# A change to a kernel

A Trainium2 kernel in raw Bass for eight cores. Each change is traced through the code before it is run; then its result is given, and at the end why.

## The inputs

From the reference program:

~~~python
D_MODEL = 2048
BATCH = 4
SEQ = 2048
DEPTH = 1
CHUNK = 64
Q_BLOCK = 128
SB_HEADS = 8
SB_HEAD_DIM = 128
SB_WIDTH = SB_HEADS * SB_HEAD_DIM
MLA_HEADS = 8
MLA_NOPE_DIM = 128
MLA_ROPE_DIM = 64
MLA_V_DIM = 128
MLA_Q_RANK = 512
MLA_KV_RANK = 256
MLA_QK_DIM = MLA_NOPE_DIM + MLA_ROPE_DIM
MLA_WIDTH = MLA_HEADS * MLA_V_DIM
MIX_WIDTH = SB_WIDTH + MLA_WIDTH
IN_COLS = 3 * SB_WIDTH + MLA_Q_RANK + MLA_KV_RANK + MLA_ROPE_DIM
D_FF = 5632
CONV_WIDTH = 3
ROPE_THETA = 10000.0
EPS = 1e-6
def setup_inputs(seed: int = 0) -> dict:
    key = jax.random.key(seed)
    ks = jax.random.split(key, 20)
    f32 = jnp.float32
    L = DEPTH
    def wt(k, shape, fan_in):
        return jax.random.normal(k, shape, f32) * fan_in ** -0.5
    def gain(k, shape):
        return 1.0 + 0.02 * jax.random.normal(k, shape, f32)
    x = jax.random.normal(ks[0], (BATCH, SEQ, D_MODEL), f32)
    positions = jnp.tile(jnp.arange(SEQ, dtype=jnp.int32)[None, :], (BATCH, 1))
    return {
        "x": x,
        "positions": positions,
        "g_attn_pre": gain(ks[1], (L, D_MODEL)),
        "w_in": wt(ks[2], (L, D_MODEL, IN_COLS), D_MODEL),
        "g_cq": gain(ks[3], (L, MLA_Q_RANK)),
        "w_uq": wt(ks[4], (L, MLA_Q_RANK, MLA_HEADS * MLA_QK_DIM), MLA_Q_RANK),
        "g_ckv": gain(ks[5], (L, MLA_KV_RANK)),
        "w_ukv": wt(ks[6], (L, MLA_KV_RANK, MLA_HEADS * (MLA_NOPE_DIM + MLA_V_DIM)), MLA_KV_RANK),
        "g_out_sb": gain(ks[7], (L, SB_WIDTH)),
        "g_out_mla": gain(ks[8], (L, MLA_WIDTH)),
        "w_o": wt(ks[9], (L, MIX_WIDTH, D_MODEL), MIX_WIDTH),
        "g_attn_post": gain(ks[10], (L, D_MODEL)),
        "g_ffn_pre": gain(ks[11], (L, D_MODEL)),
        "w_up": wt(ks[12], (L, D_MODEL, 2 * D_FF), D_MODEL),
        "conv_w": wt(ks[13], (L, CONV_WIDTH, 2 * D_FF), CONV_WIDTH),
        "conv_b": 0.02 * jax.random.normal(ks[14], (L, 2 * D_FF), f32),
        "w_down": wt(ks[15], (L, D_FF, D_MODEL), D_FF),
        "g_ffn_post": gain(ks[16], (L, D_MODEL)),
    }
~~~

## The kernel

This version passes the check below. Parts that the changes do not touch are left out, as marked.

~~~python
import math
import numpy as np
import ml_dtypes
import concourse.bass as bass
import concourse.mybir as mybir
from concourse.bass_utils import run_bass_kernel_spmd
F32 = mybir.dt.float32
BF16 = mybir.dt.bfloat16
I32 = mybir.dt.int32
AF = mybir.ActivationFunctionType
ALU = mybir.AluOpType
AX = mybir.AxisListType
PI = math.pi
D = 2048
S = 2048
NB = 4
CH = 258
CHP = 264
DFF = 5632
NCT = 44
EPS = 1e-6
NEG = -30000.0
CHUNKS = ([0, 2, 5, 7], [1, 3, 4, 6])
NKB = [4, 8, 12, 16]
GCQ, GCKV, GOSB, GOMLA, GPRE, CB, CW0, CW1, CW2, INVF, PHS, NG = 0, 4, 6, 14, 22, 38, 126, 214, 302, 390, 391, 392
IDB, ONES, NTRI, NCOM = 0, 1, 2, 3
SC_SB = 128 ** -0.5
SC_ML = 192 ** -0.5
NMS = 10
NMM = 14
class Arena:
    def __init__(self, nc, lo, hi):
        self.nc = nc
        self.free = [(lo, hi)]
        self.live = {}
        self.uid = 0
    def alloc(self, name, shape, dtype, top=False):
        bpe = 4 if dtype in (F32, I32) else 2
        n = 1
        for d in shape[1:]:
            n *= d
        size = (n * bpe + 31) // 32 * 32
        order = range(len(self.free) - 1, -1, -1) if top else range(len(self.free))
        for i in order:
            a, b = self.free[i]
            if b - a >= size:
                if top:
                    self.free[i] = (a, b - size)
                    a = b - size
                else:
                    self.free[i] = (a + size, b)
                self.uid += 1
                h = self.nc.alloc_sbuf_tensor_at(f"{name}_{self.uid}", list(shape), dtype, offset=a)
                self.live[name] = (a, size)
                return h
        raise RuntimeError(f"arena OOM for {name} size {size}; free={self.free}")
    def release(self, *names):
        for name in names:
            a, size = self.live.pop(name)
            self.free.append((a, a + size))
        self.free.sort()
        merged = []
        for a, b in self.free:
            if merged and merged[-1][1] == a:
                merged[-1] = (merged[-1][0], b)
            else:
                merged.append((a, b))
        self.free = [(a, b) for a, b in merged if b > a]
def msb_idx(s, kb):
    off = kb - (NKB[s] - 5)
    return None if off < 0 else 5 * (s // 2) + off
def mml_idx(s, kb):
    if s == 0:
        return kb
    off = kb - (NKB[s] - 5)
    return None if off < 0 else 4 + 5 * (s // 2) + off
def build_program():
    nc = bass.Bass("TRN2", target_bir_lowering=False)
    pe, act, dve, pool, sp = nc.tensor, nc.scalar, nc.vector, nc.gpsimd, nc.sync
    def din(name, shape, dtype=F32):
        return nc.dram_tensor(name, list(shape), dtype, kind="ExternalInput")
    x_p = din("x_p", [32, 128, 4, 256])
    x_own = din("x_own", [1024, D])
    x_halo = din("x_halo", [8, D])
    pos_ctx = din("pos_ctx", [1, S], I32)
    wk_d = din("wk_p", [8, 128, 16, 128])
    wv_d = din("wv_p", [4, 128, 16, 256])
    wq_d = din("wq_p", [8, 128, 16, 128])
    wckv_d = din("wckv_p", [128, 16, 256])
    wcq_d = din("wcq_p", [128, 16, 512])
    wkr_d = din("wkr_p", [128, 16, 128])
    wuq_d = din("wuq_p", [8, 128, 4, 256])
    wuk_d = din("wuk_p", [8, 128, 2, 128])
    wuv_d = din("wuv_p", [2, 128, 2, 512])
    w_o = din("w_o", [D, D])
    wup_d = din("wup_p", [NCT, 2, 128, 16, 128])
    wdn_d = din("wdn_p", [4, 11, 128, 4, 512])
    gp_d = din("gp", [128, NG])
    grow = din("grow", [3, D])
    cbf_d = din("cbf", [128, 4, 128], BF16)
    psum_d = din("pairsum", [128, 128])
    msb_d = din("msb", [128, NMS, CHP], BF16)
    mml_d = din("mml", [128, NMM, CHP], BF16)
    hf_d = din("hflag", [128, 8])
    sel_d = din("sel", [128, 8])
    out_d = nc.dram_tensor("out", [1024, D], F32, kind="ExternalOutput")
    x1s_d = nc.dram_tensor("x1s", [1024, D], F32)
    w_o_v = w_o.ap().rearrange("(k p) c -> p k c", p=128)
    def sem(name):
        return nc.alloc_semaphore(name)
    A = nc.alloc_sbuf_tensor
    cbf = A("cbf_s", [128, 4, 128], BF16)
    gp = A("gp_s", [128, NG], F32)
    pairsum = A("pairsum_s", [128, 128], F32)
    eps_t = A("eps_t", [128, 1], F32)
    ssA = A("ssA", [128, 52], F32)
    rsA = A("rsA", [128, 52], F32)
    ssF = A("ssF", [128, 32], F32)
    rsF = A("rsF", [128, 8], F32)
    hf = A("hf_s", [128, 8], F32)
    sel = A("sel_s", [128, 8], F32)
    ssq = A("ssq", [128, 2, 9], F32)
    rso = A("rso", [128, 2, 9], F32)
    psA = nc.alloc_psum_tensor("psA", [128, 4, 512], F32)
    psB = nc.alloc_psum_tensor("psB", [128, 4, 512], F32)
    def PST(i):
        return psA if i < 4 else psB
    def PS(i, lo, hi, p0=0, p1=128):
        return PST(i)[p0:p1, i % 4, lo:hi]
    def PSB(i):
        return PST(i)[:, i % 4, :].bitcast(BF16)
    def PSV(i, dims, off=0):
        return bass.AP(PST(i), (i % 4) * 512 + off, [[2048, 128]] + dims)
    mm = pe.matmul
    s_bar = sem("phase_barrier")
    passed = [0]
    def barrier():
        passed[0] += 1
        for e in (pe, act, dve, pool, sp):
            e.drain().then_inc(s_bar, 1)
            e.wait_ge(s_bar, 5 * passed[0])
    s_hf = sem("hflag_loaded")
    s_gp, s_cbf, s_const, s_cset = sem("gp_loaded"), sem("cbf_loaded"), sem("const_loaded"), sem("const_set")
    AR = Arena(nc, (nc.sbuf_base + 31) // 32 * 32, nc.sbuf_top)
    xT = AR.alloc("xT", [128, 16, S], BF16)
    xO = AR.alloc("xO", [128, 16, 4, CHP], BF16)
    ckvnT = AR.alloc("ckvnT", [128, 2, S], BF16)
    krT = AR.alloc("krT", [128, S], BF16)
    CSo = AR.alloc("CSo", [128, 4, CH], F32)
    wk = AR.alloc("wk", [128, 16, 128], BF16)
    wv = AR.alloc("wv", [128, 16, 256], BF16)
    kT = [AR.alloc("kT0", [128, S], BF16)]
    vv = [AR.alloc("vv0", [128, 16, 256], BF16)]
    wkr = AR.alloc("wkr", [128, 16, 128], BF16)
    wckv = AR.alloc("wckv", [128, 16, 256], BF16)
    NXA = 7
    xa = [AR.alloc(f"xa{i}", [128, 4, 256], F32) for i in range(NXA)]
    sq = [AR.alloc(f"sq{i}", [128, 4, 256], BF16) for i in range(3)]
    rsb = [AR.alloc(f"rsb{i}", [128, 256], F32) for i in range(2)]
    tmpi = AR.alloc("tmpi", [128, 512], I32)
    tang = AR.alloc("tang", [128, 512], F32)
    tflg = AR.alloc("tflg", [128, 512], F32)
    CS = [AR.alloc(f"CS{i}", [128, 512], F32) for i in range(2)]
    krt = AR.alloc("krt", [128, 512], F32)
    sqk = AR.alloc("sqk", [128, 4, CHP], BF16)
    rbk = AR.alloc("rbk", [128, 512], F32)
    s_pos, s_tab, s_sin = sem("pos_loaded"), sem("table_step"), sem("table_sin")
    s_xa = [sem(f"xa_loaded{i}") for i in range(NXA)]
    s_wkr, s_wckv, s_wk, s_wv, s_wq, s_wcq = (sem("wkr_loaded"), sem("wckv_loaded"), sem("wk_loaded"),
                                              sem("wv_loaded"), sem("wq_loaded"), sem("wcq_loaded"))
    s_sq, s_one, s_ln, s_rs, s_nrm = (sem("x_squared"), sem("x_summed"), sem("x_ln"), sem("x_rsqrt"), sem("x_normed"))
    s_ck, s_cks, s_ckl, s_ckll, s_ckr, s_ckn = (sem("ckv_matmul"), sem("ckv_squared"), sem("ckv_summed"), sem("ckv_ln"),
                                                sem("ckv_rsqrt"), sem("ckv_normed"))
    s_kr, s_krt, s_krs, s_krd = sem("kr_matmul"), sem("kr_rotated"), sem("kr_summed"), sem("kr_done")
    s_lo, s_sel, s_cso = sem("own_lower"), sem("own_selected"), sem("own_table")
    s_f0, s_f0e = sem("first_head_matmul"), sem("first_head_evac")
    s_cq, s_cqs, s_cql, s_cqll, s_cqr, s_cqn = (sem("cq_matmul"), sem("cq_squared"), sem("cq_summed"), sem("cq_ln"),
                                                sem("cq_rsqrt"), sem("cq_normed"))
    sp.dma_start(out=gp[:], in_=gp_d.ap()).then_inc(s_gp, 16)
    sp.dma_start(out=tmpi[:], in_=bass.AP(pos_ctx, 0, [[0, 128], [1, 512]])).then_inc(s_pos, 16)
    sp.dma_start(out=cbf[:], in_=cbf_d.ap()).then_inc(s_cbf, 16)
    pool.memset(eps_t[:], EPS).then_inc(s_cset, 1)
    pool.memset(ssA[:], 0.0).then_inc(s_cset, 1)
    pool.memset(rsA[:], 0.0).then_inc(s_cset, 1)
    pool.memset(ssq[:], 0.0).then_inc(s_cset, 1)
    F0 = []
    for n in range(4):
        F0 += [("K", n), ("V", 2 * n), ("V", 2 * n + 1)]
    F0 += [("Q", s) for s in range(4)]
    AR.release(*[f"xa{i}" for i in range(NXA)], "sq0", "sq1", "sq2")
    wcq = AR.alloc("wcq", [128, 16, 512], BF16)
    wq = AR.alloc("wq", [128, 16, 128], BF16)
    qT = [AR.alloc("qT0", [128, 4, CHP], BF16)]
    msk = AR.alloc("msk", [128, NMS, CHP], BF16)
    AR.release("wkr", "wckv")
    cqnT = AR.alloc("cqnT", [128, 4, 4, CHP], BF16)
    s_msk = sem("msb_loaded")
    def a_sp():
        def load(p):
            if p >= NXA:
                sp.wait_ge(s_nrm, p - NXA + 1)
            sp.dma_start(out=xa[p % NXA][:], in_=x_p.ap()[p]).then_inc(s_xa[p % NXA], 16)
        for p in range(4):
            load(p)
        sp.dma_start(out=sel[:], in_=sel_d.ap()).then_inc(s_const, 16)
        sp.dma_start(out=pairsum[:], in_=psum_d.ap()).then_inc(s_const, 16)
        sp.wait_ge(s_tab, 2)
        sp.dma_start(out=tmpi[:], in_=bass.AP(pos_ctx, 512, [[0, 128], [1, 512]])).then_inc(s_pos, 16)
        for p in range(4, 32):
            load(p)
            if p in (15, 23):
                n = p // 8 + 1
                sp.wait_ge(s_tab, 2 * n)
                sp.dma_start(out=tmpi[:], in_=bass.AP(pos_ctx, n * 512, [[0, 128], [1, 512]])).then_inc(s_pos, 16)
        sp.dma_start(out=hf[:], in_=hf_d.ap()).then_inc(s_hf, 16)
        sp.wait_ge(s_nrm, 32)
        sp.wait_ge(s_one, 32)
        sp.dma_start(out=msk[:], in_=msb_d.ap()).then_inc(s_msk, 16)
    def a_pool():
        pool.wait_ge(s_xa[3], 16)
        pool.dma_start(out=wckv[:], in_=wckv_d.ap(), max_dma_last_dim=8192).then_inc(s_wckv, 16)
        pool.dma_start(out=wkr[:], in_=wkr_d.ap(), max_dma_last_dim=8192).then_inc(s_wkr, 16)
        pool.dma_start(out=wk[:], in_=wk_d.ap()[0], max_dma_last_dim=8192).then_inc(s_wk, 16)
        pool.dma_start(out=wv[:], in_=wv_d.ap()[0], max_dma_last_dim=8192).then_inc(s_wv, 16)
        pool.wait_ge(s_nrm, 32)
        pool.wait_ge(s_one, 32)
        pool.dma_start(out=wcq[:], in_=wcq_d.ap(), max_dma_last_dim=8192).then_inc(s_wcq, 16)
        pool.dma_start(out=wq[:], in_=wq_d.ap()[0], max_dma_last_dim=8192).then_inc(s_wq, 16)
        pool.wait_ge(s_f0, F0.index(("K", 3)) + 1)
        pool.dma_start(out=wk[:], in_=wk_d.ap()[1], max_dma_last_dim=8192).then_inc(s_wk, 16)
        pool.wait_ge(s_f0, F0.index(("V", 7)) + 1)
        pool.dma_start(out=wv[:], in_=wv_d.ap()[1], max_dma_last_dim=8192).then_inc(s_wv, 16)
        pool.wait_ge(s_f0, len(F0))
        pool.dma_start(out=wq[:], in_=wq_d.ap()[1], max_dma_last_dim=8192).then_inc(s_wq, 16)
    def f0_parts(u):
        kind, n = F0[u]
        if kind == "K":
            return kT[0][:, n * 512:(n + 1) * 512], PS(6 + u % 2, 0, 512)
        if kind == "V":
            return vv[0][:, 2 * n:2 * n + 2, :], PSV(6 + u % 2, [[256, 2], [1, 256]])
        return qT[0][:, n, 0:CH], PS(6 + u % 2, 0, CH)
    def a_pe():
        def ones(g, q):
            if g >= 8:
                return
            p = 4 * g + q
            pe.wait_ge(s_sq, p + 1)
            if q == 0 and g >= 2:
                pe.wait_ge(s_ln, g - 1)
            for k in range(4):
                r = mm(PS(g % 2, 0, 256), cbf[:, ONES, :], sq[p % 3][:, k, :], start=(q == 0 and k == 0), stop=(q == 3 and k == 3))
            r.then_inc(s_one, 1)
        def first(u):
            kind, n = F0[u]
            if u >= 2:
                pe.wait_ge(s_f0e, u - 1)
            if kind == "K":
                pe.wait_ge(s_wk, 16)
                for k in range(16):
                    r = mm(PS(6 + u % 2, 0, 512), wk[:, k, :], xT[:, k, n * 512:(n + 1) * 512], start=(k == 0), stop=(k == 15))
            elif kind == "V":
                pe.wait_ge(s_wv, 16)
                for h in range(2):
                    for k in range(16):
                        r = mm(PS(6 + u % 2, 256 * h, 256 * h + 256), xT[:, k, (2 * n + h) * 128:(2 * n + h + 1) * 128], wv[:, k, :],
                               start=(k == 0), stop=(k == 15))
            else:
                pe.wait_ge(s_wq, 16)
                pe.wait_ge(s_sel, n + 1)
                for k in range(16):
                    r = mm(PS(6 + u % 2, 0, CH), wq[:, k, :], xO[:, k, n, 0:CH], start=(k == 0), stop=(k == 15))
            r.then_inc(s_f0, 1)
        def ckv(n, j):
            pe.wait_ge(s_wckv, 16)
            pe.wait_ge(s_nrm, 8 * n + 8)
            if n > 0:
                pe.wait_ge(s_ckn, 2 * (n - 1) + j + 1)
            for k in range(16):
                r = mm(PS(2 + j, 0, 512), wckv[:, k, j * 128:(j + 1) * 128], xT[:, k, n * 512:(n + 1) * 512], start=(k == 0), stop=(k == 15))
            r.then_inc(s_ck, 1)
        pe.wait_ge(s_cbf, 16)
        for g in range(2):
            for q in range(4):
                ones(g, q)
        for n in range(4):
            g = 2 * n + 2
            ckv(n, 0)
            ones(g, 0)
            ones(g, 1)
            ckv(n, 1)
            ones(g, 2)
            ones(g, 3)
            pe.wait_ge(s_wkr, 16)
            if n > 0:
                pe.wait_ge(s_krd, n)
            for k in range(16):
                r = mm(PS(5, 0, 512), wkr[:, k, :], xT[:, k, n * 512:(n + 1) * 512], start=(k == 0), stop=(k == 15))
            r.then_inc(s_kr, 1)
            pe.wait_ge(s_cks, 2 * n + 2)
            if n > 0:
                pe.wait_ge(s_ckll, n)
            mm(PS(4, 0, 512), cbf[:, ONES, :], sqk[:, 0:2, :].rearrange("p a b -> p (a b)")[:, 0:512], start=True, stop=False)
            mm(PS(4, 0, 512), cbf[:, ONES, :], sqk[:, 2:4, :].rearrange("p a b -> p (a b)")[:, 0:512], start=False, stop=True).then_inc(s_ckl, 1)
            ones(g + 1, 0)
            first(3 * n)
            ones(g + 1, 1)
            pe.wait_ge(s_const, 32)
            pe.wait_ge(s_krt, n + 1)
            mm(PS(5, 0, 512), pairsum[:], krt[:], start=True, stop=True).then_inc(s_krs, 1)
            first(3 * n + 1)
            ones(g + 1, 2)
            ones(g + 1, 3)
            first(3 * n + 2)
        pe.wait_ge(s_wcq, 16)
        pe.wait_ge(s_ckn, 8)
        pe.wait_ge(s_rs, 8)
        for s in range(4):
            pe.wait_ge(s_sel, s + 1)
            for j in range(4):
                if s > 0:
                    pe.wait_ge(s_cqn, 4 * (s - 1) + j + 1)
                for k in range(16):
                    r = mm(PS(j, 0, CH), wcq[:, k, j * 128:(j + 1) * 128], xO[:, k, s, 0:CH], start=(k == 0), stop=(k == 15))
                r.then_inc(s_cq, 1)
            first(12 + s)
            pe.wait_ge(s_cqs, 4 * (s + 1))
            if s == 0:
                pe.wait_ge(s_ckll, 4)
            else:
                pe.wait_ge(s_cqll, s)
            for j in range(4):
                r = mm(PS(4, 0, CH), cbf[:, ONES, :], sqk[:, j, 0:CH], start=(j == 0), stop=(j == 3))
            r.then_inc(s_cql, 1)
    def a_act():
        def square(g):
            if g >= 8:
                return
            for p in range(4 * g, 4 * g + 4):
                act.wait_ge(s_xa[p % NXA], 16 * (p // NXA + 1))
                if p >= 3:
                    act.wait_ge(s_one, p - 2)
                act.activation(sq[p % 3][:], xa[p % NXA][:], AF.Square).then_inc(s_sq, 1)
        def rsqrt(g):
            if g >= 8:
                return
            act.wait_ge(s_one, 4 * g + 4)
            if g >= 2:
                act.wait_ge(s_nrm, 4 * (g - 1))
            act.activation(rsb[g % 2][:], PS(g % 2, 0, 256), AF.Ln, scale=1.0 / D, bias=eps_t[:]).then_inc(s_ln, 1)
            act.wait_ge(s_ln, g + 1)
            act.activation(rsb[g % 2][:], rsb[g % 2][:], AF.Exp, scale=-0.5).then_inc(s_rs, 1)
        def sine(n):
            if n >= 4:
                return
            act.wait_ge(s_tab, 2 * n + 2)
            if n >= 2:
                act.wait_ge(s_krt, n - 1)
                act.wait_ge(s_cso, n - 1)
            act.activation(CS[n % 2][:], tang[:], AF.Sin).then_inc(s_sin, 1)
        def lower(n):
            act.wait_ge(s_nrm, 8 * n + 8)
            act.activation(xO[:, :, n, 2:CH], xT[:, :, 512 * n:512 * n + 256], AF.Identity, scale=sel[:, 4 + n:5 + n]).then_inc(s_lo, 1)
        def first(u):
            act.wait_ge(s_f0, u + 1)
            dst, src = f0_parts(u)
            if F0[u][0] == "Q":
                act.activation(dst, src, AF.Copy, scale=SC_SB).then_inc(s_f0e, 1)
            else:
                act.activation(dst, src, AF.Copy).then_inc(s_f0e, 1)
        act.wait_ge(s_cset, 4)
        sine(0)
        square(0)
        sine(1)
        rsqrt(0)
        square(1)
        rsqrt(1)
        act.wait_ge(s_const, 32)
        for n in range(4):
            g = 2 * n + 2
            square(g)
            for j in range(2):
                act.wait_ge(s_ck, 2 * n + j + 1)
                if n > 0 and j == 0:
                    act.wait_ge(s_ckl, n)
                act.activation(sqk[:, 2 * j:2 * j + 2, :].rearrange("p a b -> p (a b)")[:, 0:512], PS(2 + j, 0, 512), AF.Square).then_inc(s_cks, 1)
            rsqrt(g)
            lower(n)
            act.wait_ge(s_ckl, n + 1)
            if n > 0:
                act.wait_ge(s_ckn, 2 * n)
            act.activation(rbk[:], PS(4, 0, 512), AF.Ln, scale=1.0 / 256, bias=eps_t[:]).then_inc(s_ckll, 1)
            act.wait_ge(s_ckll, n + 1)
            act.activation(rbk[:], rbk[:], AF.Exp, scale=-0.5).then_inc(s_ckr, 1)
            square(g + 1)
            first(3 * n)
            act.wait_ge(s_krs, n + 1)
            act.activation(krT[:, n * 512:(n + 1) * 512], PS(5, 0, 512), AF.Copy).then_inc(s_krd, 1)
            first(3 * n + 1)
            rsqrt(g + 1)
            first(3 * n + 2)
            sine(n + 2)
        for s in range(4):
            for j in range(4):
                act.wait_ge(s_cq, 4 * s + j + 1)
                if j == 0:
                    act.wait_ge(s_ckl, 4)
                    if s > 0:
                        act.wait_ge(s_cql, s)
                act.activation(sqk[:, j, 0:CH], PS(j, 0, CH), AF.Square).then_inc(s_cqs, 1)
            first(12 + s)
            act.wait_ge(s_cql, s + 1)
            act.wait_ge(s_ckn, 8)
            if s > 0:
                act.wait_ge(s_cqn, 4 * s)
            act.activation(rbk[:, 0:CH], PS(4, 0, CH), AF.Ln, scale=1.0 / 512, bias=eps_t[:]).then_inc(s_cqll, 1)
            act.wait_ge(s_cqll, s + 1)
            act.activation(rbk[:, 0:CH], rbk[:, 0:CH], AF.Exp, scale=-0.5).then_inc(s_cqr, 1)
    s_ds, s_halo = sem("table_dve"), sem("own_halo")
    tstep, hstep = [0], [0]
    def a_dve():
        def table(n):
            def done(ins):
                ins.then_inc(s_ds, 1)
                tstep[0] += 1
                dve.wait_ge(s_ds, tstep[0])
            if n >= 4:
                return
            dve.wait_ge(s_pos, 16 * (n + 1))
            if n > 0:
                dve.wait_ge(s_sin, n)
            dve.tensor_scalar(tang[:], tmpi[:], gp[:, INVF:INVF + 1], gp[:, PHS:PHS + 1], ALU.mult, ALU.add).then_inc(s_ds, 1)
            tstep[0] += 1
            dve.wait_ge(s_ds, tstep[0])
            done(dve.tensor_scalar(tflg[:], tang[:], 1.0 / (2 * PI), None, ALU.mult))
            done(dve.tensor_copy(tmpi[:], tflg[:]))
            dve.tensor_copy(tflg[:], tmpi[:]).then_inc(s_tab, 1)
            dve.wait_ge(s_tab, 2 * n + 1)
            done(dve.scalar_tensor_tensor(tang[:], tflg[:], -2 * PI, tang[:], ALU.mult, ALU.add))
            done(dve.tensor_single_scalar(tflg[:], tang[:], PI, ALU.is_gt))
            done(dve.scalar_tensor_tensor(tang[:], tflg[:], -2 * PI, tang[:], ALU.mult, ALU.add))
            done(dve.tensor_single_scalar(tflg[:], tang[:], -PI, ALU.is_lt))
            dve.scalar_tensor_tensor(tang[:], tflg[:], 2 * PI, tang[:], ALU.mult, ALU.add).then_inc(s_tab, 1)
        def norm(g):
            if g >= 8:
                return
            dve.wait_ge(s_rs, g + 1)
            for p in range(4 * g, 4 * g + 4):
                for i in range(4):
                    k = 4 * (p % 4) + i
                    r = dve.scalar_tensor_tensor(xT[:, k, g * 256:(g + 1) * 256], xa[p % NXA][:, i, :], gp[:, GPRE + k:GPRE + k + 1],
                                                 rsb[g % 2][:], ALU.mult, ALU.mult)
                r.then_inc(s_nrm, 1)
        def select(n):
            u = sel[:, n:n + 1]
            lo = sel[:, 4 + n:5 + n]
            dve.wait_ge(s_nrm, 8 * n + 8)
            if n > 0:
                dve.tensor_scalar(xO[:, :, n, 0:2], xT[:, :, 512 * n - 2:512 * n], lo, None, ALU.mult).then_inc(s_halo, 1)
                dve.tensor_scalar(CSo[:, n, 0:2], CS[(n - 1) % 2][:, 510:512], lo, None, ALU.mult).then_inc(s_halo, 1)
            else:
                dve.memset(xO[:, :, n, 0:2], 0.0).then_inc(s_halo, 1)
                dve.memset(CSo[:, n, 0:2], 0.0).then_inc(s_halo, 1)
            dve.wait_ge(s_sin, n + 1)
            dve.tensor_scalar(CSo[:, n, 2:CH], CS[n % 2][:, 0:256], lo, None, ALU.mult).then_inc(s_halo, 1)
            dve.wait_ge(s_halo, 4 * n + 3)
            dve.scalar_tensor_tensor(xO[:, :, n, 0:2], xT[:, :, 512 * n + 254:512 * n + 256], u, xO[:, :, n, 0:2], ALU.mult, ALU.add).then_inc(s_halo, 1)
            dve.scalar_tensor_tensor(CSo[:, n, 0:2], CS[n % 2][:, 254:256], u, CSo[:, n, 0:2], ALU.mult, ALU.add)
            dve.scalar_tensor_tensor(CSo[:, n, 2:CH], CS[n % 2][:, 256:512], u, CSo[:, n, 2:CH], ALU.mult, ALU.add).then_inc(s_cso, 1)
            dve.wait_ge(s_lo, n + 1)
            dve.scalar_tensor_tensor(xO[:, :, n, 2:CH], xT[:, :, 512 * n + 256:512 * n + 512], u, xO[:, :, n, 2:CH], ALU.mult, ALU.add).then_inc(s_sel, 1)
        dve.wait_ge(s_gp, 16)
        table(0)
        table(1)
        dve.wait_ge(s_const, 32)
        norm(0)
        norm(1)
        for n in range(4):
            g = 2 * n + 2
            norm(g)
            dve.wait_ge(s_kr, n + 1)
            dve.wait_ge(s_sin, n + 1)
            if n > 0:
                dve.wait_ge(s_krs, n)
            dve.tensor_tensor(krt[:], PS(5, 0, 512), CS[n % 2][:], ALU.mult).then_inc(s_krt, 1)
            for j in range(2):
                dve.wait_ge(s_ckr, n + 1)
                dve.scalar_tensor_tensor(ckvnT[:, j, n * 512:(n + 1) * 512], PS(2 + j, 0, 512), gp[:, GCKV + j:GCKV + j + 1], rbk[:],
                                         ALU.mult, ALU.mult).then_inc(s_ckn, 1)
            norm(g + 1)
            select(n)
            table(n + 2)
        for s in range(4):
            dve.wait_ge(s_cqr, s + 1)
            for j in range(4):
                dve.scalar_tensor_tensor(cqnT[:, j, s, 0:CH], PS(j, 0, CH), gp[:, GCQ + j:GCQ + j + 1], rbk[:, 0:CH],
                                         ALU.mult, ALU.mult).then_inc(s_cqn, 1)
    a_sp()
    a_pool()
    a_pe()
    a_act()
    a_dve()
    barrier()
    AR.release("wcq", "rsb0", "rsb1", "tmpi", "tang", "tflg", "CS0", "CS1", "krt", "sqk", "rbk")
    kT.append(AR.alloc("kT1", [128, S], BF16))
    vv.append(AR.alloc("vv1", [128, 16, 256], BF16))
    qT.append(AR.alloc("qT1", [128, 4, CHP], BF16))
    oT_sb = AR.alloc("oT_sb", [128, 8, 4, CH], BF16)
    sqh = AR.alloc("sqh", [128, 4, CH], BF16)
    sqhH = AR.alloc("sqhH", [128, 4, 2], BF16)
    EZ = [AR.alloc(f"EZ{i}", [128, 2, CH], F32) for i in range(2)]
    SPt = [AR.alloc(f"SP{i}", [128, 2, CH], BF16) for i in range(2)]
    EC = AR.alloc("EC", [128, 2, CH], F32)
    Am = [AR.alloc(f"Am{i}", [128, 2, CH], BF16) for i in range(2)]
    ob = AR.alloc("ob", [128, 2, CH], F32)
    chain_a = [(3, kb) for kb in range(15, -1, -1)] + [(0, kb) for kb in range(3, -1, -1)]
    chain_b = [(2, kb) for kb in range(11, -1, -1)] + [(1, kb) for kb in range(7, -1, -1)]
    NT = 160
    def pair_of(t):
        return chain_a[t % 20], chain_b[t % 20]
    def completes(t):
        return [c for c in range(2) if pair_of(t)[c][1] == 0]
    ends = [[0, 0]]
    ncp = [0]
    for t in range(NT):
        ends.append([ends[-1][c] + (c in completes(t)) for c in range(2)])
        ncp.append(ncp[-1] + (t % 20 != 19))
    units = []
    for h in range(8):
        if h < 7:
            units += [(h, "K", n) for n in range(3)]
            if h > 0:
                units += [(h, "SS", h - 1)]
            units += [(h, "K", 3)] + [(h, "Q", n) for n in range(4)]
            if h < 6:
                units += [(h, "V", n) for n in (range(4) if h % 2 == 0 else range(4, 8))]
        else:
            units += [(h, "SS", h - 1)]
    unit_no = {u: i for i, u in enumerate(units)}
    COST = {"K": 0.2133, "Q": 0.1095, "V": 0.1115, "SS": 0.07}
    def unit_len(kind):
        return {"K": 16, "Q": 16, "V": 32, "SS": 9}[kind]
    def unit_sched():
        place = {}
        for h in range(8):
            mine = [u for u in units if u[0] == h]
            total = sum(unit_len(u[1]) * COST[u[1]] for u in mine)
            done = 0.0
            for u in mine:
                for i in range(unit_len(u[1])):
                    done += COST[u[1]]
                    if h == 7:
                        q = 10 + i // 4
                    else:
                        q = min(39, int(done / total * 37.999))
                    place.setdefault(20 * h * 2 + q, []).append((unit_no[u], i))
        return place
    place = unit_sched()
    s_pj, s_pje = sem("proj_matmul"), sem("proj_evac")
    s_z, s_ez, s_spl, s_c, s_cp = sem("z_matmul"), sem("exp_z"), sem("softplus"), sem("cum_matmul"), sem("cum_completed")
    s_ec, s_am, s_f = sem("exp_cum"), sem("weights"), sem("av_matmul")
    s_oc = [sem(f"osb_copied{c}") for c in range(2)]
    s_oe = [sem(f"osb_scaled{c}") for c in range(2)]
    s_oq = [sem(f"osb_squared{c}") for c in range(2)]
    s_oqh = sem("osb_halo_packed")
    def b_pool():
        for h in range(8):
            if h >= 2:
                pool.wait_ge(s_pj, unit_no[(h - 2, "K", 3)] + 1)
                pool.dma_start(out=wk[:], in_=wk_d.ap()[h], max_dma_last_dim=8192).then_inc(s_wk, 16)
                pool.wait_ge(s_pj, unit_no[(h - 2, "Q", 3)] + 1)
                pool.dma_start(out=wq[:], in_=wq_d.ap()[h], max_dma_last_dim=8192).then_inc(s_wq, 16)
                if h % 2 == 1 and h < 7:
                    pool.wait_ge(s_pj, unit_no[(h - 2, "V", 7)] + 1)
                    pool.dma_start(out=wv[:], in_=wv_d.ap()[(h + 1) // 2], max_dma_last_dim=8192).then_inc(s_wv, 16)
    def unit_mm(u, i):
        h, kind, n = units[u]
        b = 6 + u % 2
        if i == 0:
            if u >= 2:
                pe.wait_ge(s_pje, u - 1)
            if kind == "K":
                pe.wait_ge(s_wk, 16 * (h + 2))
            elif kind == "Q":
                pe.wait_ge(s_wq, 16 * (h + 2))
            elif kind == "V":
                pe.wait_ge(s_wv, 16 * (h // 2 + 2))
            else:
                pe.wait_ge(s_oqh, n + 1)
        if kind == "K":
            r = mm(PS(b, 0, 512), wk[:, i, :], xT[:, i, n * 512:(n + 1) * 512], start=(i == 0), stop=(i == 15))
        elif kind == "Q":
            r = mm(PS(b, 0, CH), wq[:, i, :], xO[:, i, n, 0:CH], start=(i == 0), stop=(i == 15))
        elif kind == "V":
            t, k = 2 * n + i // 16, i % 16
            r = mm(PS(b, 256 * (i // 16), 256 * (i // 16) + 256), xT[:, k, t * 128:(t + 1) * 128], wv[:, k, :], start=(k == 0), stop=(k == 15))
        elif i < 8:
            r = mm(PS(b, 2 * i, 2 * i + 2), sqh[:, i // 2, 2 + 128 * (i % 2):130 + 128 * (i % 2)], cbf[:, ONES, 0:2], start=True, stop=True)
        else:
            r = mm(PS(b, 16, 18, 0, 8), sqhH[:].rearrange("p a b -> p (a b)"), cbf[:, ONES, 0:2], start=True, stop=True)
        if i == unit_len(kind) - 1:
            r.then_inc(s_pj, 1)
    def unit_evac(u):
        h, kind, n = units[u]
        b = 6 + u % 2
        dve.wait_ge(s_pj, u + 1)
        if kind == "K":
            dve.wait_ge(s_z, 20 * h)
            dve.tensor_copy(kT[(h + 1) % 2][:, n * 512:(n + 1) * 512], PS(b, 0, 512)).then_inc(s_pje, 1)
        elif kind == "Q":
            dve.wait_ge(s_z, 20 * h)
            dve.tensor_scalar(qT[(h + 1) % 2][:, n, 0:CH], PS(b, 0, CH), SC_SB, None, ALU.mult).then_inc(s_pje, 1)
        elif kind == "V":
            dve.wait_ge(s_f, 20 * (h // 2 * 2))
            dve.tensor_copy(vv[(h // 2 + 1) % 2][:, 2 * n:2 * n + 2, :], PSV(b, [[256, 2], [1, 256]])).then_inc(s_pje, 1)
        else:
            if n > 0:
                dve.wait_ge(s_pje, unit_no[(n, "SS", n - 1)] + 1)
            dve.tensor_tensor(ssq[:, 0, 0:8], PSV(b, [[2, 8]]), ssq[:, 0, 0:8], ALU.add)
            dve.tensor_tensor(ssq[0:8, 0, 8:9], PS(b, 16, 17, 0, 8), ssq[0:8, 0, 8:9], ALU.add).then_inc(s_pje, 1)
    def b_pe():
        def z(t):
            h = t // 20
            if t % 20 == 0 and h > 0:
                last = unit_no[(h - 1, "V", 7 if h % 2 == 0 else 3)] if h < 7 else unit_no[(6, "Q", 3)]
                pe.wait_ge(s_pje, last + 1)
            if t >= 1:
                pe.wait_ge(s_ez, t)
            for c, (s, kb) in enumerate(pair_of(t)):
                mi = msb_idx(s, kb)
                r = mm(PS(c, 0, CH), kT[h % 2][:, kb * 128:(kb + 1) * 128], qT[h % 2][:, s, 0:CH], start=True, stop=(mi is None))
                if mi is not None:
                    r = mm(PS(c, 0, CH), cbf[:, IDB, :], msk[:, mi, 0:CH], start=False, stop=True)
            r.then_inc(s_z, 1)
        def complete(t):
            if t % 20 == 19:
                return
            pe.wait_ge(s_ec, t + 1)
            for c, (s, kb) in enumerate(pair_of(t)):
                if kb > 0:
                    r = mm(PS(2 + c, 0, CH), cbf[:, NCOM, :], SPt[t % 2][:, c, :], start=False, stop=True, skip_group_check=True)
            r.then_inc(s_cp, 1)
        def cumulate(t):
            pe.wait_ge(s_spl, t + 1)
            if t >= 1:
                pe.wait_ge(s_ec, t)
            for c, (s, kb) in enumerate(pair_of(t)):
                r = mm(PS(2 + c, 0, CH), cbf[:, NTRI, :], SPt[t % 2][:, c, :], start=(kb == NKB[s] - 1), stop=True, skip_group_check=True)
            r.then_inc(s_c, 1)
        def weigh(t):
            h = t // 20
            pe.wait_ge(s_am, t + 1)
            for c, (s, kb) in enumerate(pair_of(t)):
                first = kb == NKB[s] - 1
                if first and ends[t][c] > 0:
                    pe.wait_ge(s_oc[c], ends[t][c])
                r = mm(PS(4 + c, 0, CH), vv[h // 2 % 2][:, kb, (h % 2) * 128:(h % 2 + 1) * 128], Am[t % 2][:, c, :],
                       start=first, stop=(kb == 0))
            r.then_inc(s_f, 1)
# ... lines 659 to 705 left out
    def b_dve():
        def finished(q):
            for u, i in place.get(q, []):
                if i == unit_len(units[u][1]) - 1:
                    unit_evac(u)
        for t in range(NT + 3):
# ... lines 712 to 714 left out
            if e >= 0:
# ... lines 716 to 723 left out
                for c in completes(e):
                    dve.wait_ge(s_oc[c], ends[e + 1][c])
                    dve.tensor_scalar(oT_sb[:, e // 20, pair_of(e)[c][0], :], ob[:, c, :], gp[:, GOSB + e // 20:GOSB + e // 20 + 1], None,
                                      ALU.mult).then_inc(s_oe[c], 1)
            i = t - 1
# ... lines 729 to 746 left out
    barrier()
    AR.release("xT", "xO", "wk", "wv", "wq", "kT0", "kT1", "vv0", "vv1", "qT0", "qT1", "msk", "sqh", "sqhH",
               "EZ0", "EZ1", "SP0", "SP1", "EC", "Am0", "Am1", "ob")
    wo = AR.alloc("wo", [128, 16, D], BF16)
# ... lines 751 to 764 left out
    SLOTS = [3, 2, 1, 0]
# ... lines 766 to 784 left out
    def mslot(t):
        s, j = mhead[t % 20]
        return t // 20, s, j, 4 * (t // 20) + SLOTS.index(s)
# ... lines 788 to 794 left out
    def c_sp():
        sp.dma_start(out=mskm[:], in_=mml_d.ap()).then_inc(s_mml, 16)
# ... lines 797 to 834 left out
    def munit_evac(u, b):
# ... lines 836 to 842 left out
        elif kind == "qr":
            dve.tensor_tensor(qr[i][:, n, 0:CH], PS(b, 0, CH), CSo[:, n, :], ALU.mult).then_inc(s_mue, 1)
        elif kind == "kn":
            dve.tensor_copy(kn[i][:, n * 512:(n + 1) * 512], PS(b, 0, 512)).then_inc(s_mue, 1)
# ... lines 847 to 853 left out
    NP = 28
    def pro_bank(u):
        return 4 + u % 4
    def c_pe():
# ... lines 858 to 862 left out
        for t in range(NT + 2):
            if t < NT:
# ... lines 865 to 871 left out
                for e in range(2):
# ... lines 873 to 875 left out
                    mm(PS(b, 0, CH), kn[i][:, kb * 128:(kb + 1) * 128], qn[i][:, s, 0:CH], start=True, stop=False)
                    r = mm(PS(b, 0, CH), krT[:, kb * 128:(kb + 1) * 128], qr[i][:, s, 0:CH], start=False, stop=(mi is None))
                    if mi is not None:
                        r = mm(PS(b, 0, CH), cbf[:, IDB, :], mskm[:, mi, 0:CH], start=False, stop=True)
                r.then_inc(s_s, 1)
# ... lines 881 to 905 left out
    def last_of(t):
        s, j = mhead[t % 20]
        return j == NKB[s] // 2 - 1
# ... lines 909 to 932 left out
    def c_dve():
        for u in range(NP):
            munit_evac(u, pro_bank(u))
        for t in range(NT + 4):
            q = t - 2
            if 0 <= q < NT and last_of(q):
# ... lines 939 to 944 left out
                dve.wait_ge(s_om, c + 1)
                dve.tensor_scalar(oT_ml[:, h, s, :], om[c % 2][:], gp[:, GOMLA + h:GOMLA + h + 1], None, ALU.mult).then_inc(s_omg, 1)
            q = t - 3
            if q >= 0 and q % 20 == 19:
# ... lines 949 to 960 left out
    barrier()
    AR.release("cqnT", "ckvnT", "krT", "CSo", "mskm", "wuq0", "wuq1", "wuk0", "wuk1", "wuv0", "wuv1", "qn0", "qn1", "qr0", "qr1",
               "kn0", "kn1", "vm0", "vm1", "Pm0", "Pm1", "Pm2", "rd0", "rd1", "om0", "om1", "sqm", "sqmH")
    wu = [[AR.alloc(f"wu0_{hh}", [128, 16, 128], BF16) for hh in range(2)]]
# ... lines 965 to 972 left out
    ORDER = [8, 0, 1, 2, 3, 4, 5, 6, 7]
# ... lines 974 to 984 left out
    def rows(i):
        return 8 if ORDER[i] == 8 else 128
    def pool_load_wu(ct):
        i = ct % 3
        for hh in range(2):
            pool.dma_start(out=wu[i][hh][:], in_=wup_d.ap()[ct, hh]).then_inc(s_wu[i], 16)
# ... lines 991 to 993 left out
        def load_x(i):
            tb = ORDER[i]
            src = x_halo.ap() if tb == 8 else x_own.ap()[tb * 128:(tb + 1) * 128, :]
            if i >= 2:
                sp.wait_ge(s_ox1, i - 1)
            sp.dma_start(out=xr[i % 2][0:rows(i), :], in_=src).then_inc(s_xr[i % 2], 16)
# ... lines 1000 to 1010 left out
        def lhs(g, f, tb):
            o = (oT_sb, oT_ml)[g]
            if tb == 8:
                return oH[:, g, f, :]
            return o[:, f, tb // 2, 2 + 128 * (tb % 2):130 + 128 * (tb % 2)]
# ... lines 1016 to 1029 left out
        def turn(i):
            m = rows(i)
            pe.wait_ge(s_xn, i + 1)
            for q in range(4):
                e = 4 * i + q
                if e >= 2:
                    pe.wait_ge(s_h2D if q % 2 == 0 else s_h2A, (e - 2) // 2 + 1)
                for kk in range(4):
                    k = 4 * q + kk
                    r = pe.transpose(PSB(6 + q % 2)[:, kk * 128:kk * 128 + m], xnb[i % 2][0:m, k * 128:(k + 1) * 128], cbf[0:m, IDB, 0:m])
                r.then_inc(s_h2t, 1)
# ... lines 1041 to 1046 left out
    def h2_aps(i, q):
        b, tb = 6 + q % 2, ORDER[i]
        src = PSB(b)[:, 0:512].rearrange("p (a b) -> p a b", b=128)
        if tb < 8:
            off = 2 + 128 * (tb % 2)
            return h2T[:, 4 * q:4 * q + 4, tb // 2, off:off + 128], src
        return h2T[:, 4 * q:4 * q + 4, :, 0:2], src[:, :, 0:8].rearrange("p k (s j) -> p k s j", j=2)
# ... lines 1054 to 1058 left out
        def scaled(i):
            tb, m = ORDER[i], rows(i)
            for n in range(4):
                g = 4 * i + n
                act.wait_ge(s_om2, g + 1)
                if g >= 2:
                    act.wait_ge(s_y, g - 1)
                act.activation(tp[g % 2][0:m, :], PS(2 * (g % 3), 0, 512, 0, m), AF.Identity, scale=rso[0:m, 0, tb:tb + 1]).then_inc(s_tp, 1)
# ... lines 1067 to 1094 left out
        def summed(i):
            z, tb, m = i % 2, ORDER[i], rows(i)
            for n in range(4):
                g = 4 * i + n
                dve.wait_ge(s_tp, g + 1)
                if i >= 2 and n == 0:
                    dve.wait_ge(s_xsq, i - 1)
                    dve.wait_ge(s_xn, i - 1)
                    if i >= 3:
                        dve.wait_ge(s_x1[z], 16 * ((i - 3) // 2 + 1))
                dve.scalar_tensor_tensor(yv[z][0:m, n * 512:(n + 1) * 512], PS(2 * (g % 3) + 1, 0, 512, 0, m), rso[0:m, 1, tb:tb + 1],
                                         tp[g % 2][0:m, :], ALU.mult, ALU.add).then_inc(s_y, 1)
# ... lines 1107 to 1134 left out
    barrier()
    AR.release("wo", "oT_sb", "oT_ml", "gpost_b", "gffn_b", "xr0", "xr1", "yv0", "yv1", "xnb0", "xnb1", "tp0", "tp1", "oH")
    G = AR.alloc("G", [128, NCT, 1024], BF16, top=True)
    wdp = [AR.alloc(f"wdp{i}", [128, 4, 512], BF16, top=True) for i in range(4)]
# ... lines 1139 to 1142 left out
    Y = [AR.alloc(f"Y_{i}", [128, 4, 256], F32) for i in range(2)]
    Gg = AR.alloc("Gg", [128, 4, 256], F32)
    s_um, s_t2, s_t1, s_t0, s_ge, s_G = (sem("up_matmul"), sem("tap2"), sem("tap1"), sem("tap0"), sem("gelu"), sem("gated"))
    def e_pool():
        pool_load_wu(1)
        for ct in range(NCT):
            if ct + 2 < NCT:
                if ct >= 1:
                    pool.wait_ge(s_um, 8 * ct)
                pool_load_wu(ct + 2)
    def e_pe():
        for ct in range(NCT):
            i = ct % 3
            pe.wait_ge(s_wu[i], 32 * (ct // 3 + 1))
            for hh in range(2):
                if ct >= 1:
                    pe.wait_ge(s_t0, 2 * (ct - 1) + hh + 1)
                for s in range(4):
                    for k in range(16):
                        r = mm(PS(4 * hh + s, 0, CH), wu[i][hh][:, k, :], h2T[:, k, s, 0:CH], start=(k == 0), stop=(k == 15))
                    r.then_inc(s_um, 1)
# ... lines 1164 to 1177 left out
    def e_dve():
        for ct in range(NCT):
            for hh in range(2):
                n = 2 * ct + hh
                col = hh * NCT + ct
                U = PST(4 * hh)
# ... lines 1184 to 1207 left out
    def pool_load_wdp(n, cc):
        pool.dma_start(out=wdp[cc][:], in_=wdn_d.ap()[n, cc]).then_inc(s_wdp[cc], 16)
    for cc in range(4):
        pool_load_wdp(0, cc)
    barrier()
    AR.release("h2T", "A0_0", "A0_1", "A1_0", "A1_1", "Y_0", "Y_1", "Gg",
               "wu0_0", "wu0_1", "wu1_0", "wu1_1", "wu2_0", "wu2_1")
    wdp += [AR.alloc(f"wdp{i}", [128, 4, 512], BF16) for i in range(4, 11)]
# ... lines 1216 to 1224 left out
    def f_pool():
        for cc in range(4, 11):
            pool_load_wdp(0, cc)
        for n in range(1, 4):
            for cc in range(11):
                if cc < 10:
                    pool.wait_ge(s_dpc, 10 * (n - 1) + cc + 1)
                else:
                    pool.wait_ge(s_dm, 8 * n)
                pool_load_wdp(n, cc)
    def f_sp():
        sp.dma_start(out=gfp_b[:], in_=bass.AP(grow, 2 * D, [[0, 128], [1, D]])).then_inc(s_gfp, 16)
        def load(i):
            tb, half = i // 2, i % 2
            if i >= 3:
                sp.wait_ge(s_out[i % 3], 16 * (i // 3))
            sp.dma_start(out=xo[i % 3][:], in_=x1s_d.ap()[tb * 128:(tb + 1) * 128, half * 1024:(half + 1) * 1024]).then_inc(s_xo[i % 3], 16)
# ... lines 1242 to 1272 left out
    def f_act():
        for i in range(32):
            n, tb = i // 8, i % 8
            act.wait_ge(s_dm, i + 1)
            act.wait_ge(s_dq, i)
            act.activation(junkF[:], PS(tb, 0, 512), AF.Square, accum_out=ssF[:, 4 * tb + n:4 * tb + n + 1]).then_inc(s_dq, 1)
            if n == 3:
                act.wait_ge(s_dss, tb + 1)
                act.activation(rsF[:, tb:tb + 1], rsF[:, tb:tb + 1], AF.Ln, scale=1.0 / D, bias=eps_t[:]).then_inc(s_dl, 1)
                act.wait_ge(s_dl, tb + 1)
                act.activation(rsF[:, tb:tb + 1], rsF[:, tb:tb + 1], AF.Exp, scale=-0.5).then_inc(s_dr, 1)
# ... lines 1284 to 1315 left out
_NC_CACHE = {}
_PREP_ONLY = False
def _const_inputs():
    cbf = np.zeros((128, 4, 128), dtype=np.float32)
    cbf[:, 0, :] = np.eye(128)
    cbf[:, 1, :] = 1.0
    j = np.arange(128)[:, None]
    k = np.arange(128)[None, :]
    cbf[:, 2, :] = np.where(j >= k, -1.0, 0.0)
    cbf[:, 3, :] = np.where(j < k, -1.0, 0.0)
    pairsum = np.where(j % 64 == k % 64, 1.0, 0.0).astype(np.float32)
    return cbf.astype(ml_dtypes.bfloat16), pairsum
def _mask_pair(chunk, kb, real):
    col = np.arange(CH)
    qpos = np.where(col < 2, 256 * chunk - 2 + col, 256 * chunk + col - 2)
    valid = (qpos >= 0) if real else np.ones(CH, bool)
    kpos = 128 * kb + np.arange(128)
    m1 = kpos[:, None] >= qpos[None, :]
    m2 = ((kpos[:, None] // 64) > (qpos[None, :] // 64)) & valid[None, :]
    return np.where(m1, NEG, 0.0), np.where(m2, NEG, 0.0)
def _masks(r):
    msb = np.zeros((128, NMS, CHP), dtype=np.float32)
    mml = np.zeros((128, NMM, CHP), dtype=np.float32)
    for s in range(4):
        for kb in range(NKB[s]):
            m1, m2 = _mask_pair(CHUNKS[r][s], kb, True)
            i = msb_idx(s, kb)
            if i is not None:
                msb[:, i, 0:CH] = m1
            i = mml_idx(s, kb)
            if i is not None:
                mml[:, i, 0:CH] = m2
    return msb.astype(ml_dtypes.bfloat16), mml.astype(ml_dtypes.bfloat16)
def kernel(x, positions, g_attn_pre, w_in, g_cq, w_uq, g_ckv, w_ukv, g_out_sb, g_out_mla, w_o, g_attn_post,
# ... lines 1350 to 1370 left out
    def packed(w, c0, c1):
        return np.ascontiguousarray(w[:, c0:c1].reshape(w.shape[0] // 128, 128, c1 - c0).transpose(1, 0, 2))
# ... lines 1373 to 1393 left out
    for core in range(8):
# ... lines 1395 to 1408 left out
        m = dict(x_p=x_p, x_own=np.ascontiguousarray(x[b][idx]), x_halo=x_halo,
                 pos_ctx=np.ascontiguousarray(positions[b][None, :]), gp=gp, grow=grow, pairsum=pairsum,
                 cbf=cbf, msb=masks[r][0], mml=masks[r][1], hflag=hflag, sel=sel)
        m.update(weights)
# ... lines 1413 to 1419 left out
    for core in range(8):
# ... lines 1421 to 1424 left out
~~~

## The check

Each version is built for the chip and then run in the instruction-level simulator with its race detector on. The run must end, and the outputs must be finite and agree with the reference within bounds. A version can fail by a data race, a semaphore race, a deadlock, NaN or inf, wrong values, a read of memory that it has not written, or a refusal by the build. The simulator fills memory that was never written with NaN and refuses most reads of bytes that still belong to an earlier tile.

## Change 1, to the kernel above

~~~diff
--- before.py
+++ after.py
@@ -161,6 +161,7 @@
     tang = AR.alloc("tang", [128, 512], F32)
     tflg = AR.alloc("tflg", [128, 512], F32)
     CS = [AR.alloc(f"CS{i}", [128, 512], F32) for i in range(2)]
+    CSh = AR.alloc("CSh", [128, 2], F32)
     krt = AR.alloc("krt", [128, 512], F32)
     sqk = AR.alloc("sqk", [128, 4, CHP], BF16)
     rbk = AR.alloc("rbk", [128, 512], F32)
@@ -456,7 +457,7 @@
             dve.wait_ge(s_nrm, 8 * n + 8)
             if n > 0:
                 dve.tensor_scalar(xO[:, :, n, 0:2], xT[:, :, 512 * n - 2:512 * n], lo, None, ALU.mult).then_inc(s_halo, 1)
-                dve.tensor_scalar(CSo[:, n, 0:2], CS[(n - 1) % 2][:, 510:512], lo, None, ALU.mult).then_inc(s_halo, 1)
+                dve.tensor_scalar(CSo[:, n, 0:2], CSh[:], lo, None, ALU.mult).then_inc(s_halo, 1)
             else:
                 dve.memset(xO[:, :, n, 0:2], 0.0).then_inc(s_halo, 1)
                 dve.memset(CSo[:, n, 0:2], 0.0).then_inc(s_halo, 1)
@@ -465,6 +466,7 @@
             dve.wait_ge(s_halo, 4 * n + 3)
             dve.scalar_tensor_tensor(xO[:, :, n, 0:2], xT[:, :, 512 * n + 254:512 * n + 256], u, xO[:, :, n, 0:2], ALU.mult, ALU.add).then_inc(s_halo, 1)
             dve.scalar_tensor_tensor(CSo[:, n, 0:2], CS[n % 2][:, 254:256], u, CSo[:, n, 0:2], ALU.mult, ALU.add)
+            dve.tensor_copy(CSh[:], CS[n % 2][:, 510:512])
             dve.scalar_tensor_tensor(CSo[:, n, 2:CH], CS[n % 2][:, 256:512], u, CSo[:, n, 2:CH], ALU.mult, ALU.add).then_inc(s_cso, 1)
             dve.wait_ge(s_lo, n + 1)
             dve.scalar_tensor_tensor(xO[:, :, n, 2:CH], xT[:, :, 512 * n + 256:512 * n + 512], u, xO[:, :, n, 2:CH], ALU.mult, ALU.add).then_inc(s_sel, 1)
@@ -500,7 +502,7 @@
     a_act()
     a_dve()
     barrier()
-    AR.release("wcq", "rsb0", "rsb1", "tmpi", "tang", "tflg", "CS0", "CS1", "krt", "sqk", "rbk")
+    AR.release("wcq", "rsb0", "rsb1", "tmpi", "tang", "tflg", "CS0", "CS1", "CSh", "krt", "sqk", "rbk")
     kT.append(AR.alloc("kT1", [128, S], BF16))
     vv.append(AR.alloc("vv1", [128, 16, 256], BF16))
     qT.append(AR.alloc("qT1", [128, 4, CHP], BF16))
~~~

### Trace

1. The diff, in order.
   - Hunk 1 allocates `CSh`, [128, 2] F32, between `CS` and `krt`.
   - Hunk 2 makes the `CSo[:, n, 0:2]` product for n > 0 read `CSh[:]` instead of `CS[(n - 1) % 2][:, 510:512]`.
   - Hunk 3 adds `dve.tensor_copy(CSh[:], CS[n % 2][:, 510:512])`, with no increment, between two `scalar_tensor_tensor` writes of `CSo`.
   - Hunk 4 adds "CSh" to the release list after the barrier.

2. Space. Arena bytes from `xT` to `rbk`: 65536+33792+8192+4096+4128+4096+8192+4096+8192+4096+8192+28672+6144+2048+6144+4096+2048+2112+2048 = 205920. The fixed tensors from `cbf` to `rso` take about 3892, giving 209812, and `CSh` adds 32: 209844. Against the roughly 208 KiB (212992) usable, about 3 KiB remain. The later `wcq`, `wq`, `qT0`, `msk` and `cqnT` go into holes below `CSh`, which do not move. Its release merges with its neighbours. Space closes.

3. Operands. `CSh[:]` is a [128, 2] fp32 SBUF tensor matching `CSo[:, n, 0:2]`, and `lo` stays a [128, 1] scalar. The copy is SBUF to SBUF on VectorE. All legal.

4. Does the copy read a finished `CS`? `dve.wait_ge(s_sin, n + 1)` stands earlier in `select(n)`, so slot n % 2 holds table n. ACT overwrites that slot in `sine(n+2)` after `act.wait_ge(s_cso, n + 1)`, in terms of n; the increment sits on the DVE instruction after the copy, in a strict FIFO. That read is protected.

5. First use and overwrite. n = 0 takes the `memset` branch, so no unwritten read of `CSh` occurs. For n > 0, the new copy overwrites `CSh` after `dve.wait_ge(s_halo, 4 * n + 3)`, which counts the completed read of `CSh` (second increment of the trip). The write-after-read order holds.

6. Is the copy of `select(n-1)` complete when `select(n)` reads it? The Trainium skill's VectorE page says that the DRAIN does not make a same-engine read after write safe and that a semaphore does so. The surrounding code acts on this: `done` waits on `s_ds` after each step, and `s_halo` is awaited before `CSo` is read back.
   - n = 1: the copy is in `select(0)`. `table(2)` follows, and its `done` calls wait for `s_ds` counts raised by DVE instructions behind the copy. With FIFO order, the copy is covered.
   - n = 2: `table(3)` follows `select(1)` and covers it the same way.
   - n = 3: the call after `select(2)` is `table(4)`, which returns at `if n >= 4`. No `s_ds` wait happens. The last trip has to be followed separately.

7. The DVE waits from the copy in `select(2)` to the read in `select(3)`, each with its producer:
   - `s_lo` >= 3: ACT `lower(2)`, which needs `s_nrm` 24, raised by `norm(5)` before `select(2)`.
   - `norm(8)` returns at once.
   - `s_kr` >= 4: PE waits on `s_krd` 3, hence `s_krs` 3 and `s_krt` 3, whose DVE increment precedes `select(2)`.
   - `s_sin` >= 4: `sine(3)`, issued at the end of ACT's trip 1, needs `s_cso` 2, that is `select(1)`.
   - `s_krs` >= 3: again `s_krt` 3.
   - `s_ckr` >= 4: ACT's exp after `s_ckl` 4 and `s_ckn` 6; `s_ckn` 6 was raised in trip 2 before `select(2)`. PE issues `s_ckl` 4 before its `s_krt` 4 wait.
   - `norm(9)` returns.
   - `s_nrm` >= 32: `norm(7)` ran in trip 2 before `select(2)`.

8. Could some other chain carry the copy's completion back? The DVE increments behind it are `s_cso` 3, `s_sel` 3, `s_krt` 4, `s_ckn` 7 and 8, and `s_halo` 13. `sine` waits on `s_cso` only to 2. PE waits on `s_sel` and on `s_ckn` 8 after its n loop, while its `s_krt` 4 wait comes after `s_ckl` 4 was issued. The `s_halo` 15 wait comes after the read. None returns to DVE in time.

9. Several DVE instructions stand between the copy and the read, so the value would probably be right. No semaphore orders the pair, however, and a race detector goes by recorded order. The old text read `CS` under `s_sin`, which had covered the last trip.

10. Hunk 4 needs nothing further: `barrier()` drains every engine before reuse. The forecast is a data race on `CSh`, the last trip's unsynchronised same-engine read after write. Finite correct values are likely, but the detector is expected to report it first. The remaining doubt is whether it orders distant VectorE instructions by queue position.

Verdict before the run: it fails with a data race (chance of passing: 14 in 100).

### Result

The version failed with a data race.

~~~text
RaceCondition: Single-core race (core 0)
READ(CSh_29_71) without proper synchronization with prior op WRITE(CSh_29_71) which is DVE instruction #195, but this READ is only synchronized with DVE instructions through #192.
Prior Instruction I-1864 : DVE TensorCopy out=[dt.float32@CSh_29_71_set:[[2, 128], [1, 2]]] in=[dt.float32@CS0_27_69_set+510:[[512, 128], [1, 2]]] 
Current Instruction I-1878 : DVE TensorScalarPtr out=[dt.float32@CSo_5_47_set+774:[[1032, 128], [1, 2]]] in=[dt.float32@CSh_29_71_set:[[2, 128], [1, 2]], dt.float32@sel_s_set+7:[[8, 128], [1, 1]]] op0=AluOpType.mult reverse0=False op1=AluOpType.bypass reverse1=False apply_transpose=False is_tensor_scalar_addr=False is_scalar_tensor_tensor=False is_tensor_tensor_scan=False negate_second_output=False  update:S[own_halo]++1
~~~

## Why change 1 failed

Another version passed the same check. Against the failing version:

~~~diff
--- before.py
+++ after.py
@@ -416,7 +416,7 @@
             act.activation(rbk[:, 0:CH], PS(4, 0, CH), AF.Ln, scale=1.0 / 512, bias=eps_t[:]).then_inc(s_cqll, 1)
             act.wait_ge(s_cqll, s + 1)
             act.activation(rbk[:, 0:CH], rbk[:, 0:CH], AF.Exp, scale=-0.5).then_inc(s_cqr, 1)
-    s_ds, s_halo = sem("table_dve"), sem("own_halo")
+    s_ds, s_halo, s_csh = sem("table_dve"), sem("own_halo"), sem("table_tail_kept")
     tstep, hstep = [0], [0]
     def a_dve():
         def table(n):
@@ -457,6 +457,7 @@
             dve.wait_ge(s_nrm, 8 * n + 8)
             if n > 0:
                 dve.tensor_scalar(xO[:, :, n, 0:2], xT[:, :, 512 * n - 2:512 * n], lo, None, ALU.mult).then_inc(s_halo, 1)
+                dve.wait_ge(s_csh, n)
                 dve.tensor_scalar(CSo[:, n, 0:2], CSh[:], lo, None, ALU.mult).then_inc(s_halo, 1)
             else:
                 dve.memset(xO[:, :, n, 0:2], 0.0).then_inc(s_halo, 1)
@@ -466,7 +467,7 @@
             dve.wait_ge(s_halo, 4 * n + 3)
             dve.scalar_tensor_tensor(xO[:, :, n, 0:2], xT[:, :, 512 * n + 254:512 * n + 256], u, xO[:, :, n, 0:2], ALU.mult, ALU.add).then_inc(s_halo, 1)
             dve.scalar_tensor_tensor(CSo[:, n, 0:2], CS[n % 2][:, 254:256], u, CSo[:, n, 0:2], ALU.mult, ALU.add)
-            dve.tensor_copy(CSh[:], CS[n % 2][:, 510:512])
+            dve.tensor_copy(CSh[:], CS[n % 2][:, 510:512]).then_inc(s_csh, 1)
             dve.scalar_tensor_tensor(CSo[:, n, 2:CH], CS[n % 2][:, 256:512], u, CSo[:, n, 2:CH], ALU.mult, ALU.add).then_inc(s_cso, 1)
             dve.wait_ge(s_lo, n + 1)
             dve.scalar_tensor_tensor(xO[:, :, n, 2:CH], xT[:, :, 512 * n + 256:512 * n + 512], u, xO[:, :, n, 2:CH], ALU.mult, ALU.add).then_inc(s_sel, 1)
~~~

The message names the pair. The write is `dve.tensor_copy(CSh[:], CS[n % 2][:, 510:512])` from `select(2)`: its input is `CS0`. The read is `dve.tensor_scalar(CSo[:, n, 0:2], CSh[:], lo, ...)` in `select(3)`: `CSo` offset 774 is 3 × 258, and `sel` column 7 is 4 + 3.

The copy raises no semaphore. After `select(0)` and `select(1)`, `table(2)` and `table(3)` wait on `s_ds` counts raised behind the copy. After `select(2)`, `table(4)` returns at `if n >= 4`, and no other VectorE wait before the read depends on the copy. The read is therefore ordered only through instruction #192, while the copy is #195. Counted back from the copy, #192 is the third `s_halo` increment of that trip, met by `dve.wait_ge(s_halo, 4 * n + 3)` with 11.

The deciding rule comes from the message: queue order alone does not order a same-engine write and read. The VectorE page also says that the DRAIN between operations does not make such a read safe, and names a semaphore among what does.

`.then_inc(s_csh, 1)` and `dve.wait_ge(s_csh, n)`, with the semaphore declared, are a real cure. In `select(3)` the earlier kernel read `CS` there, under `s_sin`.

On a chip, six VectorE operations lie between copy and read, and that page measured one intervening operation as enough to remove stale reads. This instance is likely harmless (not run).

The trace in hindsight. Step 6 decided it by running the trips and finding that `table(4)` returns without an `s_ds` wait; steps 7 and 8 then excluded every other chain back to VectorE. The message confirms that trip: `CS0`, `CSo` offset 774. 

Recounted: 205920 + 3892 + 32 = 209844 bytes, about 3 KiB under about 208 KiB; `s_cso` 2 for `sine(3)`; `s_nrm` 32 raised by `norm(7)` before `select(2)`; `s_halo` 15 awaited after the read.

The result settles step 10's doubt: the detector does not order distant VectorE instructions by queue position. No report came for the trips at n = 1 and n = 2, which agrees with step 6. No step rested on left-out lines.

To carry over. When an added copy carries a value from one loop trip to the next on VectorE, find for every trip, the last included, an explicit drain or a wait, direct or through another engine, that follows from a semaphore raised by that copy or by a later compute instruction of the same queue; a helper that returns early on the last trips may take the only such wait with it.
